# A change to a kernel

A Trainium2 kernel in Tile. Each change is traced through the code before it is run; then its result is given, and at the end why.

## The inputs

From the reference program:

~~~python
D_MODEL = 1024
BATCH = 1
SEQ = 256
DEPTH = 2
N_A_LAYERS = DEPTH // 2
N_B_LAYERS = DEPTH - N_A_LAYERS
HEAD_DIM = 64
SB_HEADS = D_MODEL // HEAD_DIM
NSA_HEADS = D_MODEL // HEAD_DIM
NSA_KV_GROUPS = 4
NSA_HPG = NSA_HEADS // NSA_KV_GROUPS
CMP_LEN = 32
CMP_STRIDE = 16
CMP_HIDDEN = 256
SEL_LEN = 64
SEL_TOPK = 16
WINDOW = 512
D_FF = 4 * D_MODEL
ROPE_THETA = 500000.0
ROT_DIM = HEAD_DIM // 4
Q_BLOCK = 128
NORM_EPS = 1e-5
NEG = -1e30
FORCED_SCORE = 1e6
kernel_name = "yoco_stickbreaking_nsa_hybrid"
_drawn_inputs = setup_inputs
def setup_inputs(seed: int = 0) -> dict:
    key = jax.random.key(seed)
    ks = jax.random.split(key, 16)
    f32 = jnp.float32
    def w(k, shape, fan_in):
        return jax.random.normal(k, shape, f32) * fan_in ** -0.5
    x = jax.random.normal(ks[0], (BATCH, SEQ, D_MODEL), f32)
    norm_gain = 1.0 + 0.02 * jax.random.normal(ks[1], (DEPTH, 2, D_MODEL), f32)
    sb_w_qkv = w(ks[2], (N_A_LAYERS, D_MODEL, 3 * SB_HEADS * HEAD_DIM), D_MODEL)
    sb_w_o = w(ks[3], (N_A_LAYERS, SB_HEADS * HEAD_DIM, D_MODEL), SB_HEADS * HEAD_DIM)
    kv_norm = 1.0 + 0.02 * jax.random.normal(ks[4], (D_MODEL,), f32)
    nsa_w_kv = w(ks[5], (D_MODEL, 3 * 2 * NSA_KV_GROUPS * HEAD_DIM), D_MODEL)
    cmp_pos = 0.1 * jax.random.normal(ks[6], (2, CMP_LEN, HEAD_DIM), f32)
    cmp_w1 = w(ks[7], (2, CMP_LEN * HEAD_DIM, CMP_HIDDEN), CMP_LEN * HEAD_DIM)
    cmp_w2 = w(ks[8], (2, CMP_HIDDEN, HEAD_DIM), CMP_HIDDEN)
    nsa_w_q = w(ks[9], (N_B_LAYERS, D_MODEL, NSA_HEADS * HEAD_DIM + 3 * NSA_HEADS), D_MODEL)
    nsa_gate_b = 0.1 * jax.random.normal(ks[10], (N_B_LAYERS, 3 * NSA_HEADS), f32)
    nsa_w_o = w(ks[11], (N_B_LAYERS, NSA_HEADS * HEAD_DIM, D_MODEL), NSA_HEADS * HEAD_DIM)
    mlp_w1 = w(ks[12], (DEPTH, D_MODEL, D_FF), D_MODEL)
    mlp_w2 = w(ks[13], (DEPTH, D_FF, D_MODEL), D_FF)
    final_norm = 1.0 + 0.02 * jax.random.normal(ks[14], (D_MODEL,), f32)
    return {"x": x, "norm_gain": norm_gain, "sb_w_qkv": sb_w_qkv, "sb_w_o": sb_w_o,
            "kv_norm": kv_norm, "nsa_w_kv": nsa_w_kv, "cmp_pos": cmp_pos, "cmp_w1": cmp_w1,
            "cmp_w2": cmp_w2, "nsa_w_q": nsa_w_q, "nsa_gate_b": nsa_gate_b, "nsa_w_o": nsa_w_o,
            "mlp_w1": mlp_w1, "mlp_w2": mlp_w2, "final_norm": final_norm}
def setup_inputs(seed=0):
    import zlib
    import numpy as np
    out = dict(_drawn_inputs(seed))
    spreads = {}
    factors = {'kv_norm': 8.0, 'cmp_pos': 3.185, 'nsa_gate_b': 6.347, 'final_norm': 2.868}
    for name, (base, spread) in spreads.items():
        noise = np.random.default_rng([zlib.crc32(name.encode()), seed]).standard_normal(out[name].shape)
        drawn = base * np.exp(spread * noise) if base else spread * noise
        out[name] = __import__('jax').numpy.asarray(drawn.astype(out[name].dtype))
    for name, factor in factors.items():
        out[name] = (out[name] * factor).astype(out[name].dtype)
    return out
~~~

## The kernel

This version passes the check below. Parts that the changes do not touch are left out, as marked.

~~~python
import heapq
from contextlib import ExitStack
import concourse.bass as bass
import concourse.tile as tile
from concourse import mybir
from concourse._compat import with_exitstack
F32 = mybir.dt.float32
F32R = mybir.dt.float32r
BF16 = mybir.dt.bfloat16
AF = mybir.ActivationFunctionType
OP = mybir.AluOpType
AX = mybir.AxisListType
P = 128
D = 1024
T = 2
NK = D // P
NH = 16
DH = 64
NP = NH // 2
NG = 4
NC = 15
DFF = 4096
# ... lines 23 to 29 stand in the diff
GELU_C = 2.0 * 0.7978845608028654
C_ANY, C_COS, C_SIN, C_BLK, C_PW, C_ROT, C_ROS, C_CMT, C_CB, C_END = (
    0, 2, 34, 66, 74, 78, 334, 590, 846, 1102)
HW = 3 * P + 2
LAG = 200
class Order:
# ... lines 36 to 56 left out
    def run(self, until):
        while True:
# ... lines 59 to 82 left out
            if t is None or t > until:
# ... lines 84 to 89 left out
    def need(self, *chains):
        for c in chains:
            while not c.done:
                c.hurry()
                t = self.run(self.t)
                assert t is not None or c.done, "nothing left to wait for"
                if not c.done:
                    self.run(t)
            self.now = max(self.now, c.when + 20)
            self.run(self.now)
class Chain:
    def __init__(self, order, gen, rank, t):
        self.o, self.gen, self.rank, self.done, self.when = order, gen, rank, False, 0.0
        self.left, self.after, self.mine = 0, [], []
        order.at(t, self.step)
    def step(self):
        try:
            x = next(self.gen)
        except StopIteration:
            self.done, self.when = True, self.o.t
            for f in self.after:
                f()
            return
        if isinstance(x, Chain):
            if x.done:
                self.step()
            else:
                x.after.append(self.step)
# ... lines 118 to 139 left out
def hybrid_kernel(ctx, tc, x, xt, eye, gcols, gfin, wqk, wv, wo0, wkv, wvs, wq, wg, wo1, w1, w2, cw1, cw2, cpos, gate_b, consts, out):
    nc = tc.nc
    cp = ctx.enter_context(tc.tile_pool(name="cp", bufs=1))
    wp = ctx.enter_context(tc.tile_pool(name="wp", bufs=3))
    sp = ctx.enter_context(tc.tile_pool(name="sp", bufs=2))
    ps = ctx.enter_context(tc.tile_pool(name="ps", bufs=1, space=bass.MemoryType.PSUM))
    ctx.enter_context(tc.manual_schedule())
    o = Order()
    def go(gen, rank=1, lag=LAG):
        return Chain(o, gen, rank, o.now + lag)
# ... lines 150 to 152 left out
    def slot(i, shape, dt, name):
        return cp.tile(shape, dt, tag=f"e{i}", name=name, bufs=1)
    def wide_slot(i, shape, dt, name):
        return cp.tile(shape, dt, tag=f"x{i}", name=name, bufs=1)
    def B(i, name, dt=F32):
        return ps.tile([P, 512], dt, tag=f"b{i}", name=name, bufs=1)
# ... lines 159 to 165 left out
    def item(kind, n, ls, parts=1):
        items.append((kind, n, ls, parts, len(home)))
        home.extend([len(items) - 1] * parts)
        return len(items) - 1
    def feed2(src, kind="w"):
        return [feed(src[:, h * H:(h + 1) * H], H, kind) for h in range(2)]
    i_v0 = [feed(wv[:, n * 512:(n + 1) * 512], 512, parts=2, cuts=2 - n, own=True) for n in range(2)]
    i_v = [feed(wv[:, k * D:(k + 1) * D], D, parts=1 + (k < 4), cuts=1 + (k == 1), own=True) for k in range(1, NK)]
    i_qk = [feed2(wqk[p]) for p in range(NP)]
    i_o0 = [[feed2(wo0[n, i]) for n in range(2)] for i in range(2)]
    def feed_mlp(layer):
# ... lines 177 to 201 left out
                one(c, 1)
            two(c - 2, c >= 4)
        for c in (NFC - 2, NFC - 1):
# ... lines 205 to 225 stand in the diff
        raws, lands, gone, cur, path, extra, pool, open, four = [], [], 0, -1, 0.0, 0.0, None, False, None
    ws = Weights()
    ring = [l for l in range(len(loads)) if not loads[l][3]]
# ... lines 229 to 234 left out
    before, prior = [], []
    for i in range(len(items)):
        same = [x for x in range(i) if (items[x][0] in "ab") == (items[i][0] in "ab") and items[x][0] != "r"]
        cap = NT if items[i][0] in "ab" else NB
        before.append(same[-cap] if len(same) >= cap else -1)
        same = [x for x in range(i) if (items[x][0] in "ab") == (items[i][0] in "ab")]
# ... lines 241 to 253 left out
            raw = wp.tile([P, H], F32, tag="raw", name="raw", bufs=NR)
# ... lines 255 to 269 left out
    def pump():
        while ws.open and len(ws.raws) < len(loads):
            l = len(ws.raws)
            if loads[l][3] == "x":
                if ws.four is None:
# ... lines 275 to 289 left out
    def whole_part(i, p):
        off = items[i][4]
        if prior[i] is not None:
            yield ws.his[prior[i]]
        ws.his[off].finish()
    def room(i, p):
        off = items[i][4]
        if p or prior[i] is not None:
            yield ws.his[off + p - 1 if p else prior[i]]
        while ws.gone <= before[i]:
            w = Waiter()
# ... lines 301 to 303 left out
    def cast(m, a, b, on="A"):
# ... lines 305 to 307 left out
    def split(i, p):
# ... lines 309 to 312 left out
        raw = ws.raws[ls[0]][:, r]
        if ws.made[i] is None:
# ... lines 315 to 317 left out
        ws.his[off + p].finish()
        yield {"D": (150 + 1.045 * m, lambda: nc.vector.tensor_sub(lo, raw, f32(hi)), True)}
        used(ls[0])
    def add_by_queue(to, other):
        w = Waiter()
        def issue():
# ... lines 324 to 326 left out
            o.at(max(ws.path, ws.extra) + 5800, w.finish)
        return {"G": (1300, issue, False)}, w
    def sums(i, p):
# ... lines 330 to 334 left out
        if kind == "b" and items[ix][4] in ws.early:
# ... lines 336 to 339 left out
            ready.finish()
# ... lines 341 to 343 left out
        elif kind == "b":
# ... lines 345 to 349 left out
            ready.finish()
# ... lines 351 to 364 left out
        ws.his[off].finish()
# ... lines 366 to 368 left out
    class Waiter(Chain):
        def __init__(self):
            self.done, self.when, self.after, self.rank = False, 0.0, [], 0
        def finish(self):
            self.done, self.when = True, o.t
            for f in self.after:
                f()
        def hurry(self, rank=0):
            pass
    ws.his = [Waiter() for _ in home]
    ws.waiting = []
    ws.early = [items[wb[FAST[l][0]][0]][4] for l, (wa, wb) in enumerate(i_m)]
    ws.ones = {q[0]: Waiter() for q in quads}
    def W(i, part=None):
        if i > ws.cur:
            ws.cur = i
            for q in range(i, min(i + 4, len(items))):
                for c in ws.parts[q] or ():
                    c.hurry(rank_of(q))
        while any(ws.parts[q] is None for q in range(i + 1)):
            o.run(o.run(o.t))
        for p in range(items[i][3]) if part is None else (part,):
            for q in range(items[i][4] + p + 1):
                c = ws.parts[home[q]][q - items[home[q]][4]]
                if not c.done:
                    c.hurry()
            o.need(ws.parts[i][p])
        return ws.raws[items[i][2][0]] if items[i][0] == "r" else ws.made[i]
    def gone(x):
        for i in x if isinstance(x, list) else [x]:
            assert ws.gone == i, (ws.gone, i)
            ws.gone += 1
            if items[i][0] == "r":
                used(items[i][2][0])
        now, ws.waiting = ws.waiting, []
        for w in now:
            o.at(o.now, w.finish)
# ... lines 406 to 411 left out
    def mm3(o_, a, b, first, last):
        mm(o_, a[0], b[0], first, False)
        mm(o_, a[0], b[1], False, False)
        mm(o_, a[1], b[0], False, last)
# ... lines 416 to 418 left out
    def tok(xt_, k, t):
        return xt_[0][:, k, t * P:(t + 1) * P], xt_[1][:, k, t * P:(t + 1) * P]
    def both(xt_, k):
        return xt_[0][:, k, :], xt_[1][:, k, :]
    def cut(hl, a, b):
        return hl[0][:, a:b], hl[1][:, a:b]
    gc = cp.tile([P, NGN * NK], F32, name="gc")
# ... lines 426 to 449 left out
    def xt_banks(banks):
        return [B(banks[b], f"pt{b}").rearrange("p (j q) -> p j q", j=2) for b in range(2)]
    def xt_evac(pt, j, b, half, gi, xt_, rank=0.3):
        k = 4 * half + 2 * b + j
        g = gc[:, gi * NK + k:gi * NK + k + 1]
        def one():
            yield act(256, lambda: nc.scalar.activation(xt_[0][:, k, :], pt[b][:, j, :], AF.Copy, scale=g), 60)
            yield dve(256, lambda: nc.vector.scalar_tensor_tensor(
                xt_[1][:, k, :], pt[b][:, j, :], g, f32(xt_[0][:, k, :]), op0=OP.mult, op1=OP.subtract), 60)
        return go(one(), rank)
# ... lines 460 to 494 left out
    def mlp(layer, gi, x_, ch, pt, rs, pus, accs, extra, mid, order, ends, late, ap):
# ... lines 496 to 505 left out
        banks = {"z": pus[0][0], 1: extra[0], 2: accs[0], 3: accs[2], 4: accs[1], 5: accs[3], 6: extra[1], 7: extra[2]}
        held = []
# ... lines 508 to 517 left out
        def half(c, hT, h):
# ... lines 519 to 639 left out
        for c in range(2, NFC):
            if c == 5:
                scaled = go(scales(), 3)
# ... lines 643 to 691 left out
    def layer0(ap):
# ... lines 693 to 715 left out
        def v_first(n):
# ... lines 717 to 724 left out
            for t in range(T):
                mm(pv[t][n], tok(xn, 0, t)[0], w[1][:, 0:512], False, False)
            gone(i_v0[n])
        def v_proj(k):
            o.need(in_x[k])
            i = i_v[k - 1]
            for n in range(2):
                c = cut(W(i, n if k < 4 else None), n * 512, (n + 1) * 512)
                for a, b in ((0, 0), (1, 0), (0, 1)):
                    for t in range(T):
                        mm(pv[t][n], tok(xn, k, t)[a], c[b], False, k == NK - 1 and b == 1)
            gone(i)
# ... lines 737 to 774 left out
        for k in range(1, NK):
            v_proj(k)
        o.need(*rc)
        rbq = ap.tile([P, T * P], F32, name="rbq", bufs=1)
        by = ap.tile([P, T, 2], F32, name="by", bufs=1)
        pr = B(6, "pr")
# ... lines 781 to 793 left out
        live = {}
        def proj(p, s0, s1):
            for s in range(s0, s1):
                a, part, k = s // 16, s // 8 % 2, s % 8
                if s % 16 == 0:
                    live["b", p] = B((4, 5, 6, 7)[2 * p + a] if p < 2 else a, "qk")
# ... lines 800 to 802 left out
                w = cut(W(i_qk[p][a]), k * P, (k + 1) * P)
                if part == 0:
                    mm(qk, w[0], xn[2][:, k, :, :], k == 0, False)
                else:
                    mm(qk[:, 0:T * P], w[1], xn[0][:, k, :], False, k == NK - 1)
                if s % 16 == 15:
                    gone(i_qk[p][a])
# ... lines 810 to 834 left out
        def scores(g):
            zs = [[B(4 + 2 * j + hd, "z") for hd in range(2)] for j in range(2)]
            qks = []
            for j in range(2):
                qkT, ch = live.pop(("q", 2 * g + j))
                o.need(*ch)
                qks.append(qkT)
            o.tick(90)
            for j in range(2):
                for hd in range(2):
                    r = slice(hd * DH, (hd + 1) * DH)
                    mm(zs[j][hd][:, 0:256], qks[j][r, 0, P:2 * P], qks[j][r, 1, :], True, False, 2.0)
                for hd in range(2):
                    r = slice(hd * DH, (hd + 1) * DH)
                    mm(zs[j][hd][:, 256:384], qks[j][r, 0, 0:P], qks[j][r, 1, 0:P], False, True, 2.0)
                got = []
                live["e", 2 * g + j] = got, go(soft(2 * g + j, zs[j], got), 1 + 0.01 * g)
            o.tick(90)
        def turn(g, i, b):
            if i == 0:
                live["t", g] = slot(1 + g % 2, [P, 2, 2, 384], F32, "sbt"), []
            at, chains = live["t", g]
            at = at.rearrange("p j h c -> p (j h c)")
            pt = B(b, "pa")
            for c in range(4):
                j, hd, m = (4 * i + c) // 6, (4 * i + c) // 3 % 2, (4 * i + c) % 3
                got, ch = live["e", 2 * g + j]
                o.need(ch)
                p0 = hd * HW + (257, 0, P)[m]
                tr(pt[:, c * P:(c + 1) * P], got[0][:, p0:p0 + P], ident)
            into = at[:, i * 512:(i + 1) * 512]
            def gen():
                yield {"A": (590, lambda: nc.scalar.copy(into, pt), False), "D": (685, lambda: nc.vector.tensor_copy(into, pt), False)}
            chains.append(go(gen(), 0.9))
        def values(g, b):
            a, chains = live.pop(("t", g))
            o.need(*chains, *vc)
            o.tick(90)
            po = B(b, "po")
            for j in range(2):
                p = 2 * g + j
                for b in range(2):
                    for hd in range(2):
                        r = slice(hd * DH, (hd + 1) * DH)
                        cs = slice(p * P + hd * DH, p * P + (hd + 1) * DH)
# ... lines 880 to 887 left out
        for g in range(3):
            p = 2 * g + 2
            proj(p, 0, 10)
            if g:
                turn(g - 1, 0, 2)
                turn(g - 1, 1, 3)
            proj(p, 10, 16)
            if g:
                turn(g - 1, 2, 2)
            scores(g)
# ... lines 898 to 901 left out
        acc = [[B(2, "acc00"), B(3, "acc10")], [None, None]]
        out_part(oT, acc, i_o0, 0, (0, 1), oc[0:1])
        for i in range(3):
            turn(2, i, (0, 1, 7)[i])
        scores(3)
        oc[2] = values(2, 1)
        acc[1] = [B(0, "acc01"), B(1, "acc11")]
        out_part(oT, acc, i_o0, 0, (2, 3), oc[1:2])
        gone(i_o0[0][0])
        out_part(oT, acc, i_o0, 1, (0, 1, 2, 3))
        gone(i_o0[0][1])
        out_part(oT, acc, i_o0, 0, (4,), oc[2:3])
        for i in range(3):
            turn(3, i, 5 + i)
# ... lines 916 to 919 left out
        gone(i_o0[1][0])
# ... lines 921 to 926 left out
        o.need(*rs)
# ... lines 928 to 932 left out
        gone(i_o0[1][1])
        rs.append(go(res(1, 1, acc[1][1]), 0.2))
        return x1, ch, xt_banks((2, 3)), rs
    def layer1(xk, pt0, ch, ap):
# ... lines 937 to 940 left out
        cw2s = ap.tile([P, 2, 2, DH], F32, name="cw2s")
        nc.sync.dma_start(cw2s, cw2)
        wgr = slot(1, [P, NK, 48], F32, "wgr")
        nc.sync.dma_start(wgr, wg.rearrange("p (k c) -> p k c", k=NK))
        nc.sync.dma_start(cst[:, C_ROT:], consts[:, C_ROT:])
        wgs = ap.tile([P, NK, 2, DH], F32R, name="wgs")
        nc.gpsimd.memset(f32(wgs), 0.0)
        w2d = ap.tile([P, 2, 2, DH], F32, name="w2d")
# ... lines 949 to 951 left out
        nc.gpsimd.memset(kcb, 0.0)
        def small():
            yield act(384, lambda: nc.scalar.copy(wgs[:, :, 0, 0:48], wgr))
# ... lines 955 to 961 stand in the diff
        rstd = [None, None]
        rc = []
        qc = [None] * NK
        xq = x_tiles(0, "q")
        krope = [None, None]
        vsc = []
# ... lines 968 to 970 left out
        def scaled(dst, src, t, n):
            return {"A": (280 + 0.8 * n, lambda: nc.scalar.activation(dst, src, AF.Copy, scale=rstd[t]), False),
                    "D": (215 + 1.045 * n, lambda: nc.vector.tensor_scalar(dst, src, rstd[t], None, op0=OP.mult), False)}
        def key_out(t, pk):
            src = kd[:, t]
            yield scaled(src, pk.rearrange("p (m d) -> p m d", d=DH), t, 512)
# ... lines 977 to 979 left out
            s0 = sin[:, t:t + 1, 0:8].to_broadcast([P, 8, 8])
            s1 = sin[:, t:t + 1, 8:16].to_broadcast([P, 8, 8])
            yield pool(128, lambda: nc.gpsimd.tensor_mul(a, src[:, :, 0:16], c))
# ... lines 983 to 998 stand in the diff
                    rc.extend([go(rstd_of(t, rstd), 0.8) for t in range(T)])
# ... lines 1000 to 1034 stand in the diff
            o.need(smallc, *kd0c)
            pt = B(b, "ptc")
            for gp in range(2):
                for t in range(T):
                    m = c * NG + 2 * gp
                    tr(pt[:, gp * 256 + t * P:gp * 256 + (t + 1) * P],
                       kd0[:, t, m:m + 2].rearrange("p g d -> p (g d)"), ident)
            def gen():
                bs = slot((1, 0)[c], [P, 16, DH], F32, f"blk{c}")
                nc.gpsimd.memset(bs[:, :, M:DH], 0.0)
                b = bs[:, :, 0:M].rearrange("p j (g n) -> p j g n", g=NG)
                def put(g2, hf):
                    r = slice(hf * DH, (hf + 1) * DH)
                    base = pt[g2 * DH:(g2 + 1) * DH, hf:hf + 1]
                    win = bass.AP(tensor=base.tensor, offset=base.offset,
                                  ap=[list(base.ap[0]), [256, 2], [2, 16], [16, NC]])
                    pb = pos[r, c, :][:, None, :, None].to_broadcast([DH, 2, 16, NC])
                    dst = b[r, :, g2:NG:2, :].rearrange("p j g n -> p g j n")
                    return dve(480, lambda: nc.vector.tensor_tensor(dst, win, pb, op=OP.add))
                yield [put(g2, hf) for g2 in range(2) for hf in range(2)]
                blk[c] = bs
            return go(gen(), 1.2)
        def keys_tr(t, b):
            o.need(krope[t])
            pt = B(b, "ptk")
            for gg in range(2):
                for br in range(2):
                    m = br * NG + 2 * gg
                    tr(pt[:, (2 * gg + br) * P:(2 * gg + br + 1) * P], kd[:, t, m:m + 2].rearrange("p g d -> p (g d)"), ident)
            src = pt.rearrange("p (g b k) -> p g b k", g=2, b=2)
            dst = kT[:, :, :, t * P:(t + 1) * P]
            def gen():
                yield {"A": (590, lambda: nc.scalar.copy(dst, src), False), "D": (685, lambda: nc.vector.tensor_copy(dst, src), False)}
            return go(gen(), 0.9)
        def cw_proj(i):
            o.need(*gc_)
            W(i_c[0][i][0]), W(i_c[1][i][0])
            o.tick(90)
            for jj in range(8):
                j = 8 * i + jj
                for c in range(2):
                    if jj == 4:
                        W(i_c[c][i][1])
                    mm(ph[c * DH:(c + 1) * DH, 0:256], blk[c][:, j, :], W(i_c[c][i][jj // 4])[:, jj % 4 * 256:(jj % 4 + 1) * 256],
                       j == 0, j == 15, 2.0)
                if jj % 4 == 3:
                    for c in range(2):
                        gone(i_c[c][i][jj // 4])
# ... lines 1083 to 1085 left out
        def gate_proj(b):
            o.need(smallc)
            gp = B(b, "gp")
            for k in range(NK):
                o.need(qc[k])
                mm(gp, wgs[:, k].rearrange("p a c -> p (a c)"), xq[2][:, k, :, :], k == 0, k == NK - 1)
            gT = ap.tile([48, T * P], F32, name="gT")
            def gen():
                yield act(256, lambda: nc.scalar.copy(gT, gp[DH:DH + 48, 0:256]))
                yield dve(256, lambda: nc.vector.tensor_add(gT, gp[0:48, 256:512], gT))
                yield dve(256, lambda: nc.vector.tensor_add(gT, gp[0:48, 0:256], gT))
            return gT, go(gen())
        def gate_turn(gT, c, b):
            o.need(c)
            pt = B(b, "ptg")
            for t in range(T):
                tr(pt[:, t * DH:t * DH + 48], gT[:, t * P:(t + 1) * P], ident[0:48, 0:48])
            def gen():
                for t in range(T):
                    yield dve(48, lambda t=t: nc.vector.scalar_tensor_tensor(
                        gates[:, t, :], pt[:, t * DH:t * DH + 48], rstd[t], gbs, op0=OP.mult, op1=OP.add), 60)
                yield dve(96, lambda: nc.vector.tensor_scalar(gates, gates, -80.0, None, op0=OP.max))
                yield act(96, lambda: nc.scalar.activation(gates, gates, AF.Exp, scale=-1.0))
                yield dve(96, lambda: nc.vector.tensor_scalar(gates, gates, 1.0, None, op0=OP.add))
                yield dve(96, lambda: nc.vector.reciprocal(gates, gates), 450)
                yield dve(32, lambda: nc.vector.tensor_mul(
                    gany, gates[:, :, 0:16], cst[:, C_ANY:C_ANY + 2][:, :, None].to_broadcast([P, T, 16])))
            return go(gen())
        rbc_ = ap.tile([P, 2, T * P], F32, name="rbc")
        r8 = ap.tile([P, T], F32, name="r8")
        def spread(b):
            pr = B(b, "pr")
# ... lines 1118 to 1127 left out
        def q_proj(g, b, k0=0, k1=NK):
            if k0 == 0:
                qps[g] = B(b, "qp")
            qp = qps[g]
            for k in range(k0, k1):
                w = W(i_q[g][k // 4])
                for j in range(2):
                    c = k % 4 * 256 + j * P
                    o.need(qc[k])
                    mm3(qp[:, j * 256:(j + 1) * 256], cut(w, c, c + P), both(xq, k), j == 0 and k == 0, k == NK - 1)
                if k % 4 == 3:
                    gone(i_q[g][k // 4])
            if k1 < NK:
# ... lines 1141 to 1154 left out
                yield turned if g < 3 else {"D": turned["D"]}
                yield {"G": (1260, lambda: nc.gpsimd.tensor_add(m, m, s), True),
                       "D": (690, lambda: nc.vector.tensor_add(m, m, s), True)}
                qs[g] = m
            qch[g] = go(gen(), 0.8)
        qps, pvs = {}, {}
        gview = gates.rearrange("p t (c h) -> p t c h", c=3)
        pes, pTs = {}, {}
        gated = Waiter()
        def scores(p, banks):
            g, j = divmod(p, 2)
            o.need(qch[g], *kc)
            z1 = [B(banks[hd], "z1").rearrange("p (b k) -> p b k", b=2) for hd in range(2)]
            z0 = [B(banks[2 + hd], "z0")[:, 0:256].rearrange("p (b k) -> p b k", b=2) for hd in range(2)]
            x = qs[g]
            o.tick(90)
            for hd in range(2):
                r = slice(hd * DH, (hd + 1) * DH)
                mm(z1[hd], x[r, j, P:2 * P], kT[r, p // 4, :, :], True, True, 2.0)
            for hd in range(2):
                r = slice(hd * DH, (hd + 1) * DH)
# ... lines 1176 to 1180 left out
            def ex(hd, t, b):
                if t:
                    d, z, i = pe[:, hd, b * 256:(b + 1) * 256], z1[hd][:, b, :], 4 + 2 * hd + b
                else:
                    d, z, i = pe[:, hd, 512 + b * P:512 + (b + 1) * P], z0[hd][:, b, :], 2 * hd + b
                n = P * (t + 1)
                return [dve(n, lambda: nc.vector.tensor_tensor_reduce(
                    d, z, causal[:, P - t * P:2 * P], -1.0, 3e38, OP.add, OP.min, accum_out=nm[:, i:i + 1]), 100),
                    act(n, lambda: nc.scalar.activation(
                        d, d, AF.Exp, bias=nm[:, i:i + 1], scale=-1.0, accum_out=rs[:, t, hd, b:b + 1]), 150)]
            def unit(hd, t):
                (m0, e0), (m1, e1) = [ex(hd, t, b) for b in range(2)]
                yield m0
                yield [m1, e0]
                yield e1
            uc = [go(unit(hd, t), 1 + 0.01 * p) for t in (1, 0) for hd in range(2)]
            def scale():
                for c in uc:
                    yield c
                yield gated
                h = 2 * p
                yield dve(8, lambda: nc.vector.reciprocal(rs, rs), 20)
                yield dve(8, lambda: nc.vector.tensor_mul(
# ... lines 1204 to 1214 left out
            pes[p] = pe, [go(scale(), 1 + 0.01 * p)]
        def turn(p, i, bank):
            pe, c = pes[p]
            o.need(*c)
            if not i:
# ... lines 1220 to 1226 stand in the diff
            if True:
                pt = B(bank, "ptp")
                for a in range(4):
                    hd, b, m = (4 * i + a) // 6, (4 * i + a) // 3 % 2, (4 * i + a) % 3
# ... lines 1231 to 1239 left out
        def values(g, b):
            o.need(*vsc, *pcc[g // 2])
            po = B(b, "po")
            o.tick(90)
            for j in range(2):
                p = 2 * g + j
                pT, cs = pTs.pop(p)
                o.need(*cs)
                for b in range(2):
                    for t in range(T):
                        for hd in range(2):
                            q = (slice(0, 256), slice(256, 384))[t]
                            mm(po[hd * DH:(hd + 1) * DH, j * 256 + t * P:(j + 1) * 256], vs[t][:, b, (2 * (g // 2) + hd) * DH:(2 * (g // 2) + hd + 1) * DH],
                               pT[:, hd, b, q], j == 0 and b == 0 and t == 0, False, 2.0)
                for hd in range(2):
                    h = 2 * p + hd
                    mm(po[hd * DH:(hd + 1) * DH, j * 256:(j + 1) * 256], vcb[:, h // 8, h % 8, :], pcT[:, h // 8, :],
# ... lines 1257 to 1259 left out
        def gelu():
            hx = sp.tile([P, 256], F32, name="hx", tag="y")
            hu = sp.tile([P, 256], F32, name="hu", tag="y")
            yield act(256, lambda: nc.scalar.activation(hu, ph[:, 0:256], AF.Square))
            yield [act(256, lambda: nc.scalar.copy(hx, ph[:, 0:256])),
# ... lines 1265 to 1271 left out
            cmp["hu"] = hu
        def cmp_turn(b):
            o.need(hc)
            pt = B(b, "pht")
            for e in range(2):
                tr(pt[:, e * P:(e + 1) * P], cmp["hu"][:, e * P:(e + 1) * P], ident)
            hidT = ap.tile([P, 2, 2, M], F32, name="hidT")
            hv = sp.tile([P, 2, 2, 4, 2 * NC], F32, name="hv", tag="y")
            def gen():
                yield act(240, lambda: nc.scalar.copy(
                    hidT, pt[:, 0:256].rearrange("p (e c m) -> p c e m", e=2, c=2)[:, :, :, 0:M]))
                yield pool(480, lambda: nc.gpsimd.tensor_copy(
                    hv.rearrange("p e f r x -> p (e f) r x"),
                    hidT[:, 1].rearrange("p e (f x) -> p (e f) x", f=2)[:, :, None, :].to_broadcast([P, 4, 4, 2 * NC])))
            cmp["T"] = hidT, hv
            return go(gen())
        def cmp_keys(b):
            o.need(cmp["tc"])
            hidT, hv = cmp["T"]
            pc = B(b, "pkc")
            for e in range(2):
                mm(pc[:, 0:M], w2d[:, e].rearrange("p a d -> p (a d)"), hidT[:, 0, e, :], e == 0, e == 1, 4.0)
            def keys():
                yield [dve(60, lambda hf=hf: nc.vector.tensor_scalar(
                    kcb[hf * DH:(hf + 1) * DH, :, hf * NC:(hf + 1) * NC],
                    pc[hf * DH:(hf + 1) * DH, 0:M].rearrange("p (g n) -> p g n", g=NG)[:, hf:NG:2, :], 1.0, None, op0=OP.mult))
                    for hf in range(2)]
            return go(keys(), 0.1)
        def cmp_vals(pv):
            hidT, hv = cmp["T"]
            for f in range(2):
                for e in range(2):
                    mm(pv[0:8 * NC, f * DH:(f + 1) * DH], hv[:, e, f].rearrange("p r x -> p (r x)"), cw2s[:, 1, e, :],
                       f == 0 and e == 0, e == 1, 4.0)
            def vals():
                for f in range(2):
                    yield dve(512, lambda f=f: nc.vector.tensor_tensor(
                        vcb[:, f], pv[0:8 * NC, f * DH:(f + 1) * DH][:, None, :].to_broadcast([8 * NC, 8, DH]),
                        cst[0:8 * NC, C_BLK:C_BLK + 8][:, :, None].to_broadcast([8 * NC, 8, DH]), op=OP.mult))
            pcc[0].append(go(vals(), 1.25))
            pcc[1].append(pcc[0][-1])
        def cmp_scores(f, b):
            o.need(cmp["kc"], qch[2 * f], qch[2 * f + 1])
            pc = B(b, "psc")
# ... lines 1316 to 1323 left out
            return sc, go(gen(), R_SCT)
        def cmp_soft(f, sc, c, b):
            o.need(c)
            pt = B(b, "psct")
            if not f:
                cmp_vals(pt[:, 256:512])
            for t in range(T):
                tr(pt[:, t * P:(t + 1) * P], sc[:, t * P:(t + 1) * P], ident)
            def gen():
                v4 = pt[:, 0:256].rearrange("p (i c) -> p i c", i=8)[:, :, 0:30].rearrange("p i (h n) -> p i h n", h=2)
                mx = ap.tile([P, 8, 2], F32, name="cmx")
                yield dve(240, lambda: nc.vector.tensor_reduce(mx, v4, axis=AX.X, op=OP.max))
                e = ap.tile([P, T, 8, NC], F32, name="ce")
                e4 = e.rearrange("p t (i h) n -> p (t i) h n", h=2)
                yield dve(240, lambda: nc.vector.tensor_tensor(e4, v4, mx[:, :, :, None].to_broadcast([P, 8, 2, NC]), op=OP.subtract))
                yield [act(120, lambda t=t: nc.scalar.activation(e[:, t], e[:, t], AF.Exp, scale=r8[:, t:t + 1]), 60) for t in range(T)]
                sm = ap.tile([P, T, 8], F32, name="csm")
                yield dve(240, lambda: nc.vector.tensor_reduce(sm, e, axis=AX.X, op=OP.add))
                yield dve(16, lambda: nc.vector.reciprocal(sm, sm), 40)
                yield dve(16, lambda: nc.vector.tensor_mul(sm, sm, gany[:, :, 8 * f:8 * f + 8]))
                yield dve(240, lambda: nc.vector.tensor_tensor(e, e, sm[:, :, :, None].to_broadcast([P, T, 8, NC]), op=OP.mult), 0, True)
                cmp["e", f] = e
            return go(gen(), R_SOFT)
        def cmp_probs(f, c, b):
            o.need(c)
            pt = B(b, "pct")
            e = cmp["e", f]
            for t in range(T):
                tr(pt[0:8 * NC, t * P:(t + 1) * P], e[:, t].rearrange("p h n -> p (h n)"), ident)
            def gen():
                yield act(256, lambda: nc.scalar.copy(pcT[:, f, :], pt[0:8 * NC, 0:256]))
            return go(gen())
        Z = (4, 5, 6, 3)
        vcb = ap.tile([8 * NC, 2, 8, DH], F32, name="vcb")
        pcT = ap.tile([8 * NC, 2, T * P], F32, name="pcT")
        cmp = {}
        gc_ = [None, None]
# ... lines 1361 to 1410 stand in the diff
        pcc[0].append(cmp_probs(0, cmp["s0"], 0))
        turn(3, 0, 2)
        turn(3, 1, 1)
        q_proj(3, 7, 4, NK)
        turn(3, 2, 2)
        oT = o_tiles(0)
        oc = [None] * NG
        oc[0] = values(0, 0)
        cmp["s1"] = cmp_scores(1, 7)
        scores(5, Z)
        acc = [[B(0, "acc00"), B(1, "acc10")], [None, None]]
        turn(4, 0, 2)
        part(0, 0)
        cmp["s1"] = cmp_soft(1, *cmp["s1"], 7)
        turn(4, 1, 2)
        part(0, 1)
        turn(4, 2, 2)
        oc[1] = values(1, 7)
        scores(6, Z)
        pcc[1].append(cmp_probs(1, cmp["s1"], 2))
        turn(5, 0, 7)
        turn(5, 1, 2)
        part(0, 2)
        turn(5, 2, 7)
        oc[2] = values(2, 2)
        scores(7, Z)
        part(0, 3)
        gone(i_o1[0][0])
        turn(6, 0, 7)
        part(0, 4)
        part(0, 5)
        turn(6, 1, 2)
        turn(6, 2, 7)
        acc[1] = [B(4, "acc01"), B(5, "acc11")]
        part(1, 0, 1, 2, 3)
        gone(i_o1[0][1])
        turn(7, 0, 2)
        turn(7, 1, 7)
        part(1, 4)
        turn(7, 2, 3)
# ... lines 1451 to 1453 left out
        gone(i_o1[1][0])
# ... lines 1455 to 1459 left out
        o.need(*rs)
# ... lines 1461 to 1465 left out
        gone(i_o1[1][1])
# ... lines 1467 to 1473 left out
    def to_nsa(i, t, n, q, c):
# ... lines 1475 to 1477 left out
        if i == 2:
            nxt["x"] = x_tiles(1, "k")
            nxt["pt"] = xt_banks((4, 5))
            o.need(*nxt[0], *nxt[1])
# ... lines 1482 to 1488 left out
    def closing():
        fin["gf"] = gf = slot(0, [P, D], F32, "gf")
# ... lines 1491 to 1495 left out
    def finish(i, t, n, q, c):
# ... lines 1497 to 1508 left out
        def quarter(half, r, late):
            r = slice(half.start + r.start, half.start + r.stop)
# ... lines 1511 to 1513 left out
            else:
                nc.scalar.activation(y[:, r], y[:, r], AF.Copy, scale=part)
                if r.start > half.start:
                    nc.scalar.dma_start(out[t * P:(t + 1) * P, half], y[:, half])
# ... lines 1518 to 1551 left out
    scoped(mlp, "m1", 1, 3, x1, ch, pt, rs, ((2, 3), (6, 7)), (0, 1, 4, 5), (2, 3, 6), finish, ((0, 0), (0, 1), (1, 1), (1, 0)), ends, closing)
    o.need(*last[0], *last[1])
def _constants():
    import numpy as np
    c = np.zeros((P, C_END), np.float32)
    i = np.arange(P)
    inv = np.float32(500000.0) ** (-np.arange(8, dtype=np.float32) * np.float32(2.0) / np.float32(16))
    for t in range(T):
        tt = t * P + i
        end = np.arange(NC) * 16 + 31
        ok = end[None, :] <= tt[:, None]
        c[:, C_ANY + t] = ok.any(axis=1)
        ang = tt.astype(np.float32)[:, None] * inv[None, :].astype(np.float32)
        cs, sn = np.cos(ang), np.sin(ang)
        c[:, C_COS + 16 * t:C_COS + 16 * t + 16] = np.concatenate([cs, cs], 1)
        c[:, C_SIN + 16 * t:C_SIN + 16 * t + 16] = np.concatenate([-sn, sn], 1)
    c[0:8 * NC, C_BLK:C_BLK + 8] = (np.arange(8 * NC)[:, None] // NC == np.arange(8)[None, :])
    q = np.arange(T * P)
    d = i % DH
    ang = q.astype(np.float32)[None, :] * inv[d % 8].astype(np.float32)[:, None]
    rot = (d < 16)[:, None]
    c[:, C_ROT:C_ROT + T * P] = 0.125 * np.where(rot, np.cos(ang), 1.0)
    c[:, C_ROS:C_ROS + T * P] = 0.125 * np.where(rot, np.where((d < 8)[:, None], -np.sin(ang), np.sin(ang)), 0.0)
    n = i % 32
    late = (n % NC * 16 + 31)[:, None] > q[None, :]
    c[:, C_CMT:C_CMT + T * P] = np.where((n < 2 * NC)[:, None] & late, NEG, 0.0)
    c[:, C_CB:C_CB + P] = np.where(i[None, :] <= i[:, None], 0.0, NEG)
    c[:, C_PW] = -0.5
    return c
def _layout(inp):
    import numpy as np
    a = {k: np.asarray(v) for k, v in inp.items()}
    def cont(v):
        return np.ascontiguousarray(v)
    def blocks(w, nk, cw):
        k, n = w.shape
        return cont(w.reshape(k // (nk * P), nk, P, n // cw, cw).transpose(3, 0, 2, 1, 4)
                    .reshape(n // cw, k // (nk * P), P, nk * cw))
    def first(w):
        w = blocks(w, 8, 256)[:, 0].reshape(NFC, P, NK, 2, P)
        return np.concatenate([w[:2].reshape(2, P, -1), w[2:].transpose(0, 1, 3, 2, 4).reshape(NFC - 2, P, -1)])
    def second(w):
        w = w.reshape(NFC, 2, P, 2, 512)
        return cont(np.stack([w[:, 0, :, 0], w[:, 1, :, 1], w[:, 1, :, 0], w[:, 0, :, 1]], 2).reshape(NFC, P, -1))
    qkv = a["sb_w_qkv"][0]
    qk = qkv[:, :2 * D].reshape(D, 2, NP, P).transpose(0, 2, 1, 3).reshape(D, 2 * D)
    wq = a["nsa_w_q"][0]
    wkv = a["nsa_w_kv"]
    h = np.array([8 * (p // 4) + 4 * hd + p % 4 for p in range(NP) for hd in range(2)])
    hd = (h[:, None] * DH + np.arange(DH)[None, :]).reshape(-1)
    hg = (np.arange(3)[:, None] * NH + h[None, :]).reshape(-1)
    f = {
        "x": cont(a["x"][0]),
        "xt": cont(np.concatenate([a["norm_gain"].reshape(4, D)[0].reshape(NK, P).T, np.zeros((P, DH - NK), np.float32), a["x"][0].T.reshape(NK, P, T * P).transpose(1, 0, 2).reshape(P, NK * T * P)], 1)),
        "eye": np.eye(P, dtype=np.float32),
        "gcols": cont(np.concatenate([a["norm_gain"].reshape(4, D), a["kv_norm"][None], a["final_norm"][None]], 0)
                      .reshape(NGN, NK, P).transpose(2, 0, 1).reshape(P, NGN * NK)),
        "gfin": cont(a["final_norm"][None]),
        "wqk": cont(blocks(qk, 8, 256)[:, 0].reshape(NP, P, NK, 2, P).transpose(0, 1, 3, 2, 4).reshape(NP, P, -1)),
# ... lines 1611 to 1617 stand in the diff
        "w1": np.stack([first(a["mlp_w1"][i]) for i in range(2)]),
        "w2": np.stack([second(a["mlp_w2"][i]) for i in range(2)]),
        "cw1": np.stack([blocks(a["cmp_w1"][i], 8, 256)[0] for i in range(2)]),
        "cw2": cont(a["cmp_w2"].reshape(2, 2, P, DH).transpose(2, 0, 1, 3)),
        "cpos": cont(a["cmp_pos"].reshape(2, 16, 2, DH).transpose(2, 3, 0, 1).reshape(P, 2, 16)),
# ... lines 1623 to 1641 left out
~~~

## The check

Each version is built for the chip and then run in the instruction-level simulator with its race detector on. The run must end, and the outputs must be finite and agree with the reference within bounds. A version can fail by a data race, a semaphore race, a deadlock, NaN or inf, wrong values, a read of memory that it has not written, or a refusal by the build. The simulator fills memory that was never written with NaN and refuses most reads of bytes that still belong to an earlier tile. Tile gives a tile its slot at its first write; tiles of one tag take their slots in the order in which the code first writes them, while other ready work may be reordered; a deadlock over slots is found when the kernel is built. The race detector takes semaphore waits and drains, with what follows from them, as order. Queue order serves between TensorE's matmuls and transposes, except in the row-tile case below; on another engine it does not order a compute instruction's write after an earlier compute instruction's read, whatever the distance. It also counts as data races, when nothing orders them, two engines on one PSUM bank and 32-partition quadrant, reads included; two matmuls from different row tiles of one tiling mode into one bank and quadrant; and two Pool instructions in which different Q7 cores both read or both write the same 16 partitions, the cores being counted from each operand's start partition. A wait on an engine's compute instruction covers its earlier compute instructions. Most reads of SBUF or PSUM bytes last written under another tensor's name are refused, padding included.

## Change 1, to the kernel above

~~~diff
--- before.py
+++ after.py
@@ -23,7 +23,7 @@
 NFC = 16
 NGN = 6
 EVAC = (0,)
-R_GELU, R_SCT, R_SOFT = 0.7, 0.85, 0.9
+R_GELU, R_SCT, R_SOFT, R_XQ = 0.7, 0.85, 0.9, 1.0
 FAST = (tuple(range(2, 14)),) * 2
 EPS = 1e-5
 NEG = -1e30
@@ -205,21 +205,29 @@
             two(c, False)
         return wa, wb
     i_m = [feed_mlp(0)]
-    i_kv = [[feed2(wkv[n, i]) for i in range(2)] for n in range(2)]
+    i_kv = [None, None]
     i_c = [[[], []], [[], []]]
-    i_vs, i_q = [], []
+    i_vs, i_q = [], [None] * NG
+    def feed_kv(n):
+        i_kv[n] = [feed2(wkv[n, i]) for i in range(2)]
+    def feed_q(g):
+        i_q[g] = feed2(wq[g])
+    def feed_v():
+        for i in range(2):
+            i_vs.extend(feed2(wvs[i]))
     def feed_cw(i):
         for h in range(2):
             for c in range(2):
                 i_c[c][i].append(feed(cw1[c, i][:, h * H:(h + 1) * H], H, "r"))
-    i_q.append(feed2(wq[0]))
+    feed_kv(1)
+    feed_q(0)
+    feed_kv(0)
+    feed_q(1)
     feed_cw(0)
-    i_q.append(feed2(wq[1]))
     feed_cw(1)
-    i_vs.append(feed2(wvs[0]))
-    i_q.append(feed2(wq[2]))
-    i_vs.append(feed2(wvs[1]))
-    i_q.append(feed2(wq[3]))
+    feed_q(2)
+    feed_v()
+    feed_q(3)
     i_o1 = [[feed2(wo1[n, i]) for n in range(2)] for i in range(2)]
     i_m.append(feed_mlp(1))
     class Weights:
@@ -955,7 +963,7 @@
             yield dve(384, lambda: nc.vector.tensor_sub(wgs[:, :, 1, 0:48], wgr, f32(wgs[:, :, 0, 0:48])), port=True)
             yield pool(128, lambda: nc.gpsimd.tensor_copy(causal[:, P:2 * P], cst[:, C_CB:C_CB + P]))
             yield pool(256, lambda: nc.gpsimd.tensor_copy(w2d, cw2s[:, 0, :, None, :].to_broadcast([P, 2, 2, DH])))
-        smallc = go(small(), 3, 6000)
+        smallc = go(small(), 1.5, 6000)
         kd0 = slot(0, [P, T, 2 * NG, DH], F32, "kd0")
         kd = slot(2, [P, T, 2 * NG, DH], F32, "kd")
         vs = [ap.tile([P, 2, 256], F32, name=f"vs{t}") for t in range(T)]
@@ -983,16 +991,17 @@
             yield pool(64, lambda: nc.gpsimd.tensor_mul(b[:, :, 0:8], src[:, :, 8:16], s0))
             yield pool(64, lambda: nc.gpsimd.tensor_mul(b[:, :, 8:16], src[:, :, 0:8], s1))
             yield pool(128, lambda: nc.gpsimd.tensor_add(src[:, :, 0:16], a, b), 60)
-        def value_out(br, t, pk):
-            yield scaled(vs[t][:, br, :], pk[:, t * 256:(t + 1) * 256], t, 256)
+        def value_out(t):
+            yield scaled(vs[t].rearrange("p b c -> p (b c)"), pvs[t], t, 512)
         def first_out(t, pk):
             yield scaled(kd0[:, t], pk.rearrange("p (m d) -> p m d", d=DH), t, 512)
-        def kv_proj(n, banks, mid=None):
-            pk = [B(b, "pk") for b in banks]
-            for k in range(NK):
-                if k == 4 and mid is not None:
-                    mid()
-                if n == 0 and k == 2:
+        pks = {}
+        def kv_proj(n, banks, k0, k1):
+            if k0 == 0:
+                pks[n] = [B(b, "pk") for b in banks]
+            pk = pks[n]
+            for k in range(k0, k1):
+                if n == 1 and k == 2:
                     o.need(*nxt[2], *nxt[3])
                     pt1 = xt_banks((6, 7))
                     ch.extend(xt_turn(pt1, 1, 4, xk))
@@ -1000,35 +1009,33 @@
                     for half in range(2):
                         for b in range(2):
                             for j in range(2):
-                                qc[4 * half + 2 * b + j] = xt_evac((pt0, pt1)[half], j, b, half, 2, xq, 2.5)
+                                qc[4 * half + 2 * b + j] = xt_evac((pt0, pt1)[half], j, b, half, 2, xq, R_XQ)
                 w = W(i_kv[n][k // 4][k % 4 // 2])
-                if n == 0:
+                if n == 1:
                     o.need(ch[k])
                 for t in range(T):
                     mm3(pk[t], tok(xk, k, t), cut(w, k % 2 * 512, (k % 2 + 1) * 512), k == 0, k == NK - 1)
                 if k % 2:
                     gone(i_kv[n][k // 4][k % 4 // 2])
+            if k1 < NK:
+                return
             o.need(*rc)
             for t in range(T):
                 if n == 0:
                     kd0c.append(go(first_out(t, pk[t])))
                 else:
                     krope[t] = go(key_out(t, pk[t]), 0.9)
-        def v_proj(br, b, k0, k1):
-            if k0 == 0:
-                pvs[br] = B(b, "pk")
-            pk = pvs[br]
+        def v_proj(k0, k1):
+            for t in range(T if k0 == 0 else 0):
+                pvs[t] = B((1, 7)[t], "pk")
             for k in range(k0, k1):
-                w, c = W(i_vs[br][k // 4]), k % 4 * 256
+                w, c = W(i_vs[k // 2]), k % 2 * 512
                 for t in range(T):
-                    mm3(pk[:, t * 256:(t + 1) * 256], tok(xk, k, t), cut(w, c, c + 256),
-                        k == 0 and t == 0, k == NK - 1)
-                if k % 4 == 3:
-                    gone(i_vs[br][k // 4])
-            if k1 < NK:
-                return
-            for t in range(T):
-                vsc.append(go(value_out(br, t, pk), 1.1))
+                    mm3(pvs[t], tok(xk, k, t), cut(w, c, c + 512), k == 0, k == NK - 1)
+                if k % 2:
+                    gone(i_vs[k // 2])
+            if k1 == NK:
+                vsc.extend(go(value_out(t), 1.1) for t in range(T))
         M = NG * NC
         blk = [None, None]
         def gather_tr(c, b):
@@ -1220,7 +1227,7 @@
                 if p % 4 == 3:
                     pT = wide_slot(1, [P, 2, 2, 384], F32, "pT")
                 else:
-                    pT = slot((1, 0, 2)[p % 4], [P, 2, 2, 384], F32, "pT")
+                    pT = slot((2, 1, 0)[p % 4], [P, 2, 2, 384], F32, "pT")
                 pTs[p] = pT, []
             pT, cs = pTs[p]
             flat = pT.rearrange("p h b c -> p (h b c)")
@@ -1361,50 +1368,50 @@
         qch, kc, pcc = [None] * NG, [], [[], []]
         def part(n, *ks):
             out_part(oT, acc, i_o1, n, ks, [oc[k // 2] for k in ks])
-        kv_proj(0, (0, 1))
-        def gathers():
-            gc_[0] = gather_tr(0, 4)
-            gc_[1] = gather_tr(1, 5)
-        kv_proj(1, (2, 3), gathers)
         def tables():
             yield {"A": (2700, lambda: nc.scalar.preload_act_table_set("natural_log_exp_and_others"), False)}
+        kv_proj(1, (0, 1), 0, NK)
         go(tables(), 1)
         rbc = spread(4)
         kT = ap.tile([P, 2, 2, T * P], F32, name="kT")
         q_proj(0, 7)
-        gT = gate_proj(1)
+        kv_proj(0, (0, 1), 0, 2)
         for t in range(T):
-            kc.append(keys_tr(t, 2 + t))
-        ph = B(0, "ph")
+            kc.append(keys_tr(t, 2 + 4 * t))
+        kv_proj(0, (0, 1), 2, 4)
+        scores(0, Z)
+        gT = gate_proj(2)
+        kv_proj(0, (0, 1), 4, 6)
+        gate_turn(*gT, 2).after.append(gated.finish)
+        scores(1, Z)
+        kv_proj(0, (0, 1), 6, NK)
+        q_proj(1, 7, 0, 4)
+        gc_[0] = gather_tr(0, 2)
+        gc_[1] = gather_tr(1, 0)
+        turn(0, 0, 1)
+        q_proj(1, 7, 4, NK)
+        turn(0, 1, 0)
+        turn(0, 2, 2)
+        scores(2, Z)
+        ph = B(1, "ph")
         cw_proj(0)
-        gate_turn(*gT, 2).after.append(gated.finish)
-        scores(0, Z)
-        q_proj(1, 7)
+        turn(1, 0, 2)
+        turn(1, 1, 0)
+        turn(1, 2, 2)
         cw_proj(1)
         hc = go(gelu(), R_GELU)
-        scores(1, Z)
-        v_proj(0, 1, 0, 4)
-        turn(0, 0, 2)
-        turn(0, 1, 0)
-        v_proj(0, 1, 4, NK)
-        turn(0, 2, 2)
-        q_proj(2, 7, 0, 2)
+        q_proj(2, 7, 0, 4)
+        scores(3, Z)
+        q_proj(2, 7, 4, NK)
         cmp["tc"] = cmp_turn(0)
-        scores(2, Z)
-        q_proj(2, 7, 2, 4)
+        v_proj(0, 4)
         cmp["kc"] = cmp_keys(0)
-        q_proj(2, 7, 4, 5)
-        turn(1, 0, 2)
-        turn(1, 1, 1)
-        q_proj(2, 7, 5, NK)
-        turn(1, 2, 2)
+        v_proj(4, 6)
         cmp["s0"] = cmp_scores(0, 0)
-        scores(3, Z)
-        v_proj(1, 1, 0, 4)
+        turn(2, 0, 2)
+        turn(2, 1, 2)
+        v_proj(6, NK)
         cmp["s0"] = cmp_soft(0, *cmp["s0"], 0)
-        turn(2, 0, 2)
-        turn(2, 1, 7)
-        v_proj(1, 1, 4, NK)
         turn(2, 2, 2)
         scores(4, Z)
         q_proj(3, 7, 0, 4)
@@ -1611,7 +1618,7 @@
         "wv": blocks(qkv[:, 2 * D:], 8, D)[0, 0],
         "wo0": blocks(a["sb_w_o"][0], 4, 512),
         "wkv": blocks(np.concatenate([wkv[:, :512], wkv[:, 512:768], wkv[:, 1024:1280]], 1), 4, 512),
-        "wvs": blocks(np.concatenate([wkv[:, 768:1024], wkv[:, 1280:]], 1), 8, 256)[:, 0],
+        "wvs": blocks(np.concatenate([wkv[:, 768:1024], wkv[:, 1280:]], 1), 4, 512)[0],
         "wq": blocks(wq[:, hd], 8, 256)[:, 0],
         "wg": blocks(wq[:, D:][:, hg], 8, 48)[0, 0],
         "wo1": blocks(a["nsa_w_o"][0][hd], 4, 512),
~~~

### Trace

1. The diff, in order.
   - R_XQ = 1.0 is added, a rank for the `xq` evacuations.
   - The feed order becomes kv1, q0, kv0, q1, cw0, cw1, q2, v, q3. `i_vs` becomes a flat list of four items.
   - `smallc` changes rank from 3 to 1.5.
   - `value_out`, `kv_proj` and `v_proj` are rewritten: `pks`, `pvs`, banks (0,1) for both kv passes, banks 1 and 7 for values.
   - The `pT` slots become `(2, 1, 0)[p % 4]` on tags e2, e1, e0.
   - The main sequence of `layer1` is reordered, with other banks.
   - `wvs` is laid out as `blocks(..., 4, 512)[0]`.

2. Feed order against consumption. `gone` asserts `ws.gone == i`, so consumption must follow the feed. The new sequence runs kv_proj(1), q_proj(0), kv_proj(0) in pieces, q_proj(1) in two halves, cw_proj(0), cw_proj(1), q_proj(2), v_proj, q_proj(3). That is the feed order. Within cw, `feed_cw(i)` appends h0c0, h0c1, h1c0, h1c1, and the `gone` loop goes jj=3 (c 0, 1), then jj=7 (c 0, 1). The order matches.

3. The `wvs` layout. `blocks(w, 4, 512)` on 1024 by 512 gives (1, 2, P, 2048), and `[0]` leaves (2, P, 2048). `feed2(wvs[i])` cuts it in two, so four items hold two k each. In `v_proj`, k=0 uses item 0 columns 0:512, k=3 item 1 columns 512:1024, k=7 item 3. `k % 2 * 512` fits. Columns 0:256 are the first branch and 256:512 the second, so `vs[t].rearrange("p b c -> p (b c)")` receives them in branch order, as `vs[t][:, b, ...]` reads them. The values agree.

4. kv_proj. Pass 1 comes first and now carries `if n == 1 and k == 2`, making the second half of `ch` and `qc`; `o.need(ch[k])` is also on n == 1. Pass 0 follows and finds `xk` complete. `krope` is set at the end of kv_proj(1), before `keys_tr` needs it; `kd0c` is filled at the end of kv_proj(0), before `gather_tr` needs it. `rc` is filled in the first pass. `pks[0]` reuses banks 0 and 1 after `key_out` reads `pks[1]`; those chains are already started, and no PE instruction behind them is needed. This closes.

5. Banks through the middle. `keys_tr` uses banks 2 and 6, `scores` banks 4, 5, 6, 3, the gate banks 2, q_proj bank 7. `gather_tr(0, 2)` and `gather_tr(1, 0)` follow the whole of kv_proj(0). `turn(0, 0, 1)` takes bank 1 after `first_out` has read it. `ph = B(1)` follows `turn(0, 0, 1)`, and `pvs[0]` in bank 1 follows `gelu`, which reads `ph`. Each earlier tile has its readers earlier in the code.

6. The e-tags, listed by owner.
   - e0: `kd0`, then `blk1` (`slot((1, 0)[c], ...)` with c=1), then `pT` of p=2.
   - e1: `wgr`, then `blk0` (c=0), then `pT` of p=1.
   - e2: `kd`, then `pT` of p=0.
   
   All have bufs=1, so an owner's first write must wait until every access to the previous owner has finished.

7. e2 first: does `pT` of p=0 meet `kd` still in use? `kd` is last read by the transposes of `keys_tr`, both issued before scores(0); `turn(0, 0, 1)` is later. It closes. For e0, `blk1` is first written in the `gen` of `gather_tr(1, 0)`, after the `kd0` transposes of both gathers. The `pT` of p=2 comes with `turn(2, 0, 2)`, after cw_proj(1). Those close too.

8. e1: `wgr` is last read in `small()`, and `gather_tr` does `o.need(smallc, *kd0c)`; `blk0` can take the slot. Next is `pT` of p=1. The new sequence reads `cw_proj(0)`, `turn(1, 0, 2)`, `turn(1, 1, 0)`, `turn(1, 2, 2)`, `cw_proj(1)`. Is `blk0` finished at `turn(1, 0, 2)`?

9. `cw_proj(i)` runs `j = 8 * i + jj` and multiplies with `blk[c][:, j, :]` for both c. cw_proj(0) reads j 0 to 7; cw_proj(1) reads j 8 to 15, the last with stop at j == 15. So `blk0` has eight matmuls still to come when turn(1) starts. In the old code all of turn(0) and turn(1) came after `cw_proj(1)`, and p=0 held e1.

10. Following turn(1) on the engines. `turn(1, 0, 2)` allocates `slot(1, ...)` and sends four transposes to PSUM bank 2. The evacuation writes `pT`, the first write of a new tile on e1; the exact lines of that copy are left out, but `flat = pT.rearrange(...)` and the twelve 128-column blocks over three turns show the target. That write must wait for the release of `blk0`, which depends on the matmuls of cw_proj(1).

11. `turn(1, 2, 2)` takes bank 2 again, tag b2 with bufs=1. Its transposes write a new `ptp` there, so they wait until the copy of turn(1, 0) has read the old one. They stand on the TensorE queue ahead of cw_proj(1), in the written order that `tc.manual_schedule()` keeps, and the Trainium skill's page on TensorE states that matmuls start and complete in program order, only weight loads being pulled ahead. The cycle is: transposes of turn(1, 2) wait for the copy, the copy waits for `blk0`, `blk0` waits for cw_proj(1), and cw_proj(1) stands behind the transposes.

12. Could something open the cycle? `Order` is a time model in Python that chooses emission order; its `need` does not release a slot. The chain could be emitted later only if nothing needed its effect, but `turn(1, 2, 2)` needs bank 2 before cw_proj(1) is written in the code, whichever moment the copy is emitted. The c=1 half, `blk1` on e0, is not involved, but one tile is enough.

13. Remaining places. The `pT` of p=4 (e2) follows values(0), p=5 (e1) follows it as well, and p=6 (e0) follows values(1), which read p=2 and p=3. `gated` is finished by the gate chain before scores(1). No other fault shows.

14. Forecast: the slot conflict on e1 is there on every schedule and appears as a wait cycle when slots are assigned, before any value is computed. The expected failure is a deadlock, found at the build.

Verdict before the run: it deadlocks (chance of passing: 4 in 100).

### Result

The version deadlocked.

~~~text
DeadlockException: Deadlock detected!
Tile pT_3472 (needed by I-3483, InstTensorCopy from kernel.py::1242) is waiting for a slot of tag 'e1' of pool 'cp' (bufs=1); all of that tag's slots are held by blk0_3353.
Tile ptp_3486 (needed by I-3487, InstMatmult from kernel.py::425) is waiting for a slot of tag 'b2' of pool 'ps' (bufs=1); all of that tag's slots are held by ptp_3473.
Tile raw_3504 (needed by I-3505, InstDMACopy from kernel.py::267) is waiting for a slot of tag 'raw' (without tag= or offset=, a tile's tag is its name) of pool 'wp' (bufs=6); all of that tag's slots are held by raw_3196, raw_3207, raw_3448, raw_3450, raw_3467, raw_3469.
If the tiles on a line above must be live at the same time, raise bufs= for their tag or give some of them another tag.
  line 1645, in kernel: with _tile.TileContext(nc) as tc:
~~~

## Trying a fix

Steps 8 to 11 found it: `pT_3472` waits for `e1`, held by `blk0_3353`, which `cw_proj(1)` still reads; `ptp_3486` waits for `b2`, held by `ptp_3473`. The `raw_3504` line follows from the stalled weight reads. The repair here writes the second `pT` only after `cw_proj(1)`; until then, with the tags as they are, `blk0`, `blk1` and the first `pT` hold all three tags.

~~~diff
--- before.py
+++ after.py
@@ -1396,9 +1396,9 @@
         ph = B(1, "ph")
         cw_proj(0)
+        cw_proj(1)
+        hc = go(gelu(), R_GELU)
         turn(1, 0, 2)
         turn(1, 1, 0)
         turn(1, 2, 2)
-        cw_proj(1)
-        hc = go(gelu(), R_GELU)
         q_proj(2, 7, 0, 4)
         scores(3, Z)
~~~

All sixteen `blk0` products now stand ahead of turn(1), so `e1` is released without anything behind it, and bank 2 follows. The turns still precede `scores(3, Z)`, so the order of turns and scores is unchanged, and the weight items keep their feed order. Later `pT` owners follow their readers. The remaining risk is a hidden second fault: `scores(0, Z)` now precedes `gate_proj`, which used to need `smallc`, and `smallc` writes `causal`. Chance of passing: 85 in 100.

The patched version passed the check.

The run confirms that breaking the e1 cycle is enough; the patched version was not run on a chip. The patch cures the fault and gives up only the place of `turn(1, ...)` between the two `cw_proj` halves. That the `raw` line "follows from the stalled weight reads" is likely, not shown. "used to need `smallc`" is wrong: `gate_proj` still does, but no longer before `scores(0, Z)`. That risk did not show.

## Why change 1 failed

The rule, from the code and the message: tag e1 has `bufs=1`, so a new tile's first write waits for every access to the old one. On TensorE, whose instructions `tc.manual_schedule()` keeps in the order written here, that wait closes into a cycle once the old tile's last reader stands behind an instruction that needs the write's effect. Before the change both halves of `cw_proj` preceded `turn(0, 0, 2)`, so `blk0` and `blk1` were finished before any `pT` was written.

On a chip. The build stops while the instructions are being ordered, so no program exists and nothing reaches a chip.

The trace in hindsight. The forecast was right, by the right cause, and steps 8 to 11 decided it. Step 10 rested on left-out copy lines; the message's InstTensorCopy, for which the new `pT` needs its slot, settles that doubt. Step 13 is false in "`gated` is finished by the gate chain before scores(1)": `gate_turn(*gT, 2).after.append(gated.finish)` only registers the finish there, and it fires when that chain ends; the wait is `yield gated` in `scale`. The slots that step 13 lists for p=4, 5 and 6 hold. The failing build settled nothing about the values or the later banks; the patched version keeps those banks and passed.

To carry over. When a reordering moves the first write of a single-slot tag ahead of the old tile's last reader, check whether that reader must wait, by its engine's queue order or through another dependency, for an instruction that needs the delayed write's effect.
